# A change to a kernel

A Trainium2 kernel in Tile for eight cores. Each change is traced through the code before it is run; then its result is given, and at the end why.

## The inputs

From the reference program:

~~~python
D_MODEL = 2048
BATCH = 1
SEQ = 256
DEPTH = 2
HEAD_DIM = 128
N_MIX_HEADS = D_MODEL // HEAD_DIM
A_HEADS = 3 * N_MIX_HEADS // 4
A_WIDTH = A_HEADS * HEAD_DIM
B_GROUPS = N_MIX_HEADS - A_HEADS
B_GROUP_DIM = HEAD_DIM
B_WIDTH = B_GROUPS * B_GROUP_DIM
EVEN_IN_WIDTH = 3 * A_WIDTH + B_WIDTH
DILATED_CONFIGS = ((128, 1), (512, 4), (2048, 16))
C_HEADS = D_MODEL // (2 * HEAD_DIM)
C_QK_WIDTH = C_HEADS * 2 * HEAD_DIM
C_V_DIM = 2 * HEAD_DIM
ODD_IN_WIDTH = 2 * C_QK_WIDTH + C_HEADS * C_V_DIM
D_FF = 4 * D_MODEL
NUM_BUCKETS = 32
MAX_DISTANCE = 1024
BIAS_HEADS = A_HEADS + C_HEADS
Q_BLOCK = 128
NORM_EPS = 1e-6
NEG_INF = -1e30
N_EVEN = (DEPTH + 1) // 2
N_ODD = DEPTH // 2
kernel_name = "hybrid_dilated_fourier_diffattn_encoder"
_drawn_inputs = setup_float32
def setup_float32(seed: int = 0) -> dict:
    key = jax.random.key(0)
    ks = jax.random.split(key, 20)
    f32 = jnp.float32
    nrm = lambda k, shape, s: jax.random.normal(k, shape, f32) * s
    return {
        'x': nrm(ks[0], (BATCH, SEQ, D_MODEL), 1.0),
        'norm_mix_g': 1.0 + nrm(ks[1], (DEPTH, D_MODEL), 0.02),
        'norm_ffn_g': 1.0 + nrm(ks[2], (DEPTH, D_MODEL), 0.02),
        'norm_final_g': 1.0 + nrm(ks[3], (D_MODEL,), 0.02),
        'rel_bias_table': nrm(ks[4], (NUM_BUCKETS, BIAS_HEADS), 0.3),
        'w_in_even': nrm(ks[5], (N_EVEN, D_MODEL, EVEN_IN_WIDTH), D_MODEL ** -0.5),
        'w_fnet': nrm(ks[6], (N_EVEN, B_GROUPS, B_GROUP_DIM, B_GROUP_DIM), B_GROUP_DIM ** -0.5),
        'w_out_even': nrm(ks[7], (N_EVEN, D_MODEL, D_MODEL), D_MODEL ** -0.5),
        'w_qkv_odd': nrm(ks[8], (N_ODD, D_MODEL, ODD_IN_WIDTH), D_MODEL ** -0.5),
        'lambda_q1': nrm(ks[9], (N_ODD, HEAD_DIM), 0.1),
        'lambda_k1': nrm(ks[10], (N_ODD, HEAD_DIM), 0.1),
        'lambda_q2': nrm(ks[11], (N_ODD, HEAD_DIM), 0.1),
        'lambda_k2': nrm(ks[12], (N_ODD, HEAD_DIM), 0.1),
        'subln_g': 1.0 + nrm(ks[13], (N_ODD, C_V_DIM), 0.02),
        'w_out_odd': nrm(ks[14], (N_ODD, D_MODEL, D_MODEL), D_MODEL ** -0.5),
        'w_ff1': nrm(ks[15], (DEPTH, D_MODEL, D_FF), D_MODEL ** -0.5),
        'w_ff2': nrm(ks[16], (DEPTH, D_FF, D_MODEL), 0.5 * D_FF ** -0.5),
    }
def setup_float32(seed=0):
    import zlib
    import numpy as np
    out = dict(_drawn_inputs(seed))
    spreads = {}
    factors = {'norm_mix_g': 3.287,
     'norm_ffn_g': 3.589,
     'norm_final_g': 8.68,
     'lambda_q1': 3.092,
     'subln_g': 35.814,
     'lambda_q2': 3.531}
    for name, (base, spread) in spreads.items():
        noise = np.random.default_rng([zlib.crc32(name.encode()), seed]).standard_normal(out[name].shape)
        drawn = base * np.exp(spread * noise) if base else spread * noise
        out[name] = __import__('jax').numpy.asarray(drawn.astype(out[name].dtype))
    for name, factor in factors.items():
        out[name] = (out[name] * factor).astype(out[name].dtype)
    return out
def setup_inputs():
    return {k: jnp.asarray(v).astype(jnp.bfloat16) for k, v in setup_float32(0).items()}
~~~

## The kernel

This version passes the check below. Parts that the changes do not touch are left out, as marked.

~~~python
import math
import ml_dtypes
import numpy as np
import concourse.bass as bass
from concourse import mybir
BF = mybir.dt.bfloat16
F32 = mybir.dt.float32
HF = mybir.dt.float16
AF = mybir.ActivationFunctionType
OP = mybir.AluOpType
AX = mybir.AxisListType.X
D = 2048
EPS = 1e-6
GS = 16.0
FS = 4.0
# ... lines 16 to 20 left out
def input_shard_spec():
    return {
        "w_fnet": (None, ("core_a", "core_b"), None, None),
        "w_out_even": (None, None, ALL),
        "w_out_odd": (None, None, ALL),
        "w_ff1": (None, None, ALL),
        "w_ff2": (None, ALL, None),
    }
def _bucket(rel):
    half, exact = 16, 8
    n = np.abs(rel)
    nf = np.maximum(n, 1).astype(np.float32)
    large = exact + (np.log(nf / np.float32(exact)) / np.float32(math.log(1024 / exact)) * np.float32(half - exact)).astype(np.int32)
    large = np.minimum(large, half - 1)
    return np.where(rel > 0, half, 0) + np.where(n < exact, n, large)
def _consts():
    bf = ml_dtypes.bfloat16
    y = np.arange(512)
    rel = y - 255
    onehot = np.zeros((32, 512), np.float32)
    valid = y <= 510
    onehot[_bucket(rel)[valid], y[valid]] = 1.0
    cnt = (np.abs(rel) <= 64).astype(int) + (rel % 4 == 0) + (rel % 16 == 0)
    lnc = np.where(cnt > 0, np.log(np.maximum(cnt, 1)), -1e30).astype(np.float32)
    lnc[511] = 0.0
    s = np.arange(256)
    ang = 2 * np.pi * np.outer(s, s) / 256
    cs = np.cos(ang).reshape(2, 128, 256).transpose(1, 0, 2).reshape(128, 512)
    sn = np.sin(ang).reshape(2, 128, 256).transpose(1, 0, 2).reshape(128, 512)
    c = np.arange(128)
    angc = 2 * np.pi * np.outer(c, c) / 128
    cc = np.cos(angc)
# ... lines 53 to 69 stand in the diff
    w_in = ins["w_in_even"][0]
    w_qkv = ins["w_qkv_odd"][0]
    SYNC = mybir.DependencyInfo(mybir.DependencyClass.Sync, mybir.DependencyReason.DATA)
    from contextlib import ExitStack
    with ExitStack() as es:
        es.enter_context(nc.allow_non_contiguous_dma(reason="small loads"))
        W = es.enter_context(tc.sbuf_pool(name="W", bufs=1))
        A = es.enter_context(tc.sbuf_pool(name="A", bufs=1))
        PP = es.enter_context(tc.psum_pool(name="P", bufs=8))
        es.enter_context(tc.manual_schedule(engines={mybir.EngineType.PE}))
        DP = es.enter_context(tc.tile_pool(name="DR", bufs=1, space=bass.MemoryType.DRAM))
        def bank(dt=F32):
            n = 512 if dt == F32 else 1024
            return PP.tile([128, n], dt, name="bank", tag="bank")
        zer = A.tile([128, 128], HF, name="zer")
        nc.vector.memset(zer[:], 0.0)
        zer4 = A.tile([128, 512], HF, name="zer4")
        nc.gpsimd.memset(zer4[:], 0.0)
        def zb(n):
            bs = [bank() for _ in range(n)]
            for b in bs:
                nc.tensor.matmul(b[:], zer[:], zer4[:], start=True, stop=False, skip_group_check=True)
            return bs
        def mma(out, lhsT, rhs, stop):
            nc.tensor.matmul(out, lhsT, rhs, start=False, stop=stop, skip_group_check=True)
        bulk = []
        def bulk_dma(out, in_, depth=4):
            d = nc.sync.dma_start(out=out, in_=in_)
            if len(bulk) >= depth:
                tc.add_manual_dep(d.ins, bulk[-depth].ins.name, SYNC, reason="bulk depth")
            bulk.append(d)
            return d
# ... lines 102 to 118 stand in the diff
        wv = W.tile([128, 16, 256], BF, name="wv", tag="wv")
        w_in_v = w_in.rearrange("(k p) c -> p k c", p=128)
        col0 = nc.s_assert_within(pp * 384 + hh * 256, 0, 1408)
# ... lines 122 to 135 stand in the diff
        tabc = A.tile([32, 3], BF, name="tabc")
        tab = ins["rel_bias_table"]
# ... lines 138 to 148 stand in the diff
        nc.gpsimd.dma_start(out=rows[4:6, :], in_=ins["norm_ffn_g"][1, bass.ds(gpid * 256, 256)].rearrange("(k p) -> k p", p=128))
        nc.gpsimd.dma_start(out=rows[6:8, :], in_=ins["norm_final_g"][bass.ds(gpid * 256, 256)].rearrange("(k p) -> k p", p=128))
        nc.gpsimd.dma_start(out=rows[8:10, :], in_=ins["subln_g"][0].rearrange("(k p) -> k p", p=128))
        for i, nm in enumerate(("lambda_q1", "lambda_q2", "lambda_k1", "lambda_k2")):
# ... lines 153 to 170 stand in the diff
        nc.vector.memset(mhalf[:], -0.5)
        warm = bank()
# ... lines 173 to 192 stand in the diff
                    nc.vector.tensor_scalar(xT[:, kk, :], tp[:, k * 256:(k + 1) * 256], gm0[:, kk:kk + 1], None, op0=OP.mult)
                else:
                    nc.scalar.activation(xT[:, kk, :], tp[:, k * 256:(k + 1) * 256], AF.Copy, scale=gm0[:, kk:kk + 1])
        def ssq_x(kq):
            cs_ = slice(kq * 512, (kq + 1) * 512)
            nc.scalar.activation(junk[:], xs[:, 0, cs_], AF.Square, accum_out=ssqp[:, 0, kq:kq + 1])
            nc.vector.scalar_tensor_tensor(junk2[:], xs[:, 1, cs_], 1.0, xs[:, 1, cs_], op0=OP.mult, op1=OP.mult, accum_out=ssqp[:, 1, kq:kq + 1])
        b1, b2, bv = zb(3)
        def proj_qk(kq):
            for (dst, wt, c0) in ((b1[:, 0:256], wq1, 0), (b1[:, 256:512], wk, 0), (b2[:, 0:256], wq2, 0), (b2[:, 256:512], wk, 128)):
                for k in range(kq * 4, kq * 4 + 4):
                    mma(dst, wt[:, k, c0:c0 + 128], xT[:, k, :], k == 15)
        def proj_v(kq):
# ... lines 206 to 214 stand in the diff
        proj_qk(1)
        ssq_x(2)
        transpose_x(3)
        proj_qk(2)
        ssq_x(3)
        nc.vector.tensor_reduce(ssq0[:].rearrange("p (t o) -> p t o", o=1), ssqp[:], axis=AX, op=OP.add)
        def rstd_of(ssum, nm):
            ms = A.tile([128, 2], F32, name="ms" + nm)
            nc.vector.tensor_scalar(ms[:], ssum, 1.0 / (D * GS * GS), EPS / (GS * GS), op0=OP.mult, op1=OP.add)
            r = A.tile([128, 2], F32, name="r" + nm)
            nc.gpsimd.tensor_tensor(r[:], ms[:], mhalf[:], op=OP.pow)
            return r
# ... lines 227 to 233 stand in the diff
            R = A.tile([128, 256], F32, name="R" + nm, tag="Rrep")
            nc.vector.tensor_copy(R[:], b[:, 0:256])
# ... lines 236 to 253 stand in the diff
        nc.tensor.matmul(fw[:, 128:256], csin, wf[:], start=True, stop=True)
        wcs = A.tile([128, 256], HF, name="wcs")
        nc.vector.tensor_scalar(wcs[:], fw[:, 0:256], math.sqrt(128.0) / math.sqrt(256.0 * 128.0), None, op0=OP.mult)
        xres = A.tile([128, 2, 256], F32, name="xres")
        gc = A.tile([128, 14], F32, name="gc")
        nlam = A.tile([128, 1], F32, name="nlam")
# ... lines 260 to 266 stand in the diff
            nc.vector.tensor_tensor(lp[:], gc[:, 10:12], gc[:, 12:14], op=OP.mult)
            lps = bank()
            nc.tensor.matmul(lps[:, 0:2], onesf[:], lp[:], start=True, stop=True)
            le = A.tile([128, 2], F32, name="le")
            nc.scalar.activation(le[:], lps[:, 0:2], AF.Exp)
            nc.vector.tensor_tensor(nlam[:], le[:, 1:2], le[:, 0:1], op=OP.subtract)
            nc.vector.tensor_scalar(nlam[:], nlam[:], -LAM_INIT, None, op0=OP.add)
            nc.vector.tensor_scalar(gsub[:], gc[:, 8:10], 1.0 - LAM_INIT, None, op0=OP.mult)
# ... lines 275 to 281 stand in the diff
                inc = cc.remote_dma_broadcast_einops(out, in_, remote_sem=cc.sems[0], repeat="R p f -> S p R f")
                cc.wait_inc(cc.sems[0], inc, acquire=[out])
        def alltoall(out, in_, stream):
            with tc.collective(replica_groups=GROUPS, shared_outs=[out], sems=1, stream=stream) as cc:
                inc = cc.remote_dma_broadcast_einops(out, in_, remote_sem=cc.sems[0], rearrange="R P S F -> S P R F")
                cc.wait_inc(cc.sems[0], inc, acquire=[out])
        def load_wout(name):
            w = W.tile([128, 16, 256], BF, name="wout", tag="wout")
            v = ins[name][0].rearrange("(k p) c -> p k c", p=128)
            for j in range(4):
                bulk_dma(w[:, j * 4:(j + 1) * 4, :], v[:, j * 4:(j + 1) * 4, :])
            return w
        def load_ff1(l):
            ts = {}
            v = ins["w_ff1"][l].rearrange("(r cb p) c -> cb p r c", cb=2, p=128)
            for cb in range(2):
                for j in range(8):
                    t = W.tile([128, 1024], BF, name=f"f1_{cb}_{j}", tag=f"f1_{cb}_{j}")
                    bulk_dma(t[:], v[cb, :, j, :])
                    ts[cb, j] = t
            return ts
        def load_ff2(l):
            ts = []
            v = ins["w_ff2"][l].rearrange("(k p) c -> p k c", p=128)
            for j in range(8):
                t = W.tile([128, 2048], BF, name=f"f2_{j}", tag=f"f2_{j}")
                for hf in range(2):
                    bulk_dma(t[:, hf * 1024:(hf + 1) * 1024], v[:, j, hf * 1024:(hf + 1) * 1024])
                ts.append(t)
            return ts
        wout0 = load_wout("w_out_even")
        ff1_0 = load_ff1(0)
# ... lines 314 to 322 stand in the diff
            nc.vector.tensor_reduce(nm_[:], S[:].rearrange("p (t k) -> p t k", t=2), axis=AX, op=OP.max, negate=True)
            p = A.tile([128, 2, 256], HF, name="p" + nm)
            s = A.tile([128, 2], F32, name="s" + nm)
            for t in range(2):
                nc.scalar.activation(p[:, t, :], S[:, t * 256:(t + 1) * 256], AF.Exp, bias=nm_[:, t:t + 1], accum_out=s[:, t:t + 1])
            rs = A.tile([128, 2], F32, name="rs" + nm)
            nc.vector.reciprocal(rs[:], s[:])
            if mul is not None:
# ... lines 331 to 337 stand in the diff
            b = bank() if n == 1 else zb(1)[0]
            for jb in range(2):
                for t in range(2):
                    for i, (p, dg) in enumerate(parts):
                        o = b[:, jb * 256 + t * 128:jb * 256 + (t + 1) * 128]
                        if n == 1:
                            nc.tensor.matmul(o, p[:, t, jb * 128:(jb + 1) * 128], dg[:, t, :], start=True, stop=True)
                        else:
                            mma(o, p[:, t, jb * 128:(jb + 1) * 128], dg[:, t, :], i == n - 1)
            pT = A.tile([128, 2, 256], HF, name="pT" + nm)
            nc.vector.tensor_copy(pT[:, 0, :], b[:, 0:256])
            nc.scalar.copy(pT[:, 1, :], b[:, 256:512])
            return pT
        def qk_evac(b, R, nm):
            q = A.tile([128, 256], HF, name="q" + nm)
            k = A.tile([128, 256], HF, name="k" + nm)
            nc.vector.scalar_tensor_tensor(q[:], b[:, 0:256], QSCALE, R[:], op0=OP.mult, op1=OP.mult)
            nc.vector.tensor_tensor(k[:], b[:, 256:512], R[:], op=OP.mult)
            return q, k
        def v_evac(b, r, nm):
            v = A.tile([128, 2, 256], HF, name="v" + nm)
            for t in range(2):
                nc.scalar.activation(v[:, t, :], b[:, t * 256:(t + 1) * 256], AF.Copy, scale=r[:, t:t + 1])
            return v
        q1, k1 = qk_evac(b1, R0, "a")
        q2, k2 = qk_evac(b2, R0, "b")
        proj_v(0)
        S1 = logits(0, q1, k1[:])
        p1, d1 = softmax(S1, "a")
        S2 = logits(1, q2, k2[:])
        p2, d2 = softmax(S2, "b")
        proj_v(1)
        fa_ = bank()
        for t in range(2):
            nc.tensor.matmul(fa_[:, t * 256:(t + 1) * 256], q2[:, t * 128:(t + 1) * 128], wcs[:], start=True, stop=True)
        fas = A.tile([128, 2, 256], HF, name="fas")
        nc.scalar.copy(fas[:].rearrange("p a b -> p (a b)"), fa_[:])
        proj_v(2)
# ... lines 376 to 387 stand in the diff
            nc.tensor.matmul(o1[:, 0:256], v0[:, jb, 0:128], pT1[:, jb, :], start=(jb == 0), stop=(jb == 1))
        nc.scalar.copy(so[0][:], o1[:, 0:256])
        gather(go[0][:], so[0][:], "a")
        obs = A.tile([128, 256], F32, name="obs")
        nc.vector.tensor_scalar(obs[:], ob[:, 0:256], hsel[:, 0:1], None, op0=OP.mult)
        pT2 = transposed([(p2, d2)], "b")
        o2 = bank()
        for jb in range(2):
            nc.tensor.matmul(o2[:, 0:256], v0[:, jb, 128:256], pT2[:, jb, :], start=(jb == 0), stop=(jb == 1))
        nc.vector.scalar_tensor_tensor(so[1][:], o2[:, 0:256], hsel[:, 1:2], obs[:], op0=OP.mult, op1=OP.add)
        gather(go[1][:], so[1][:], "b")
        wq1v = w_qkv.rearrange("(r cb p) c -> cb p r c", cb=2, p=128)
        wqkv1 = {}
        def load_qkv1():
            wqkv1["q"] = W.tile([128, 16, 256], BF, name="w1q", tag="wk")
            wqkv1["k"] = W.tile([128, 16, 256], BF, name="w1k", tag="wv")
            wqkv1["v", 0] = W.tile([128, 8, 256], BF, name="w1v0", tag="wq1")
            wqkv1["v", 1] = W.tile([128, 8, 256], BF, name="w1v1", tag="wq2")
            for cb in range(2):
                for s3, nm in enumerate(("q", "k", "v")):
                    for jh in range(2):
                        if nm == "v":
                            dst = wqkv1["v", cb][:, jh * 4:(jh + 1) * 4, :]
# ... lines 411 to 417 stand in the diff
                nc.vector.tensor_scalar(xg[:, cb, :], xres[:, cb, :], gc[:, gcol + cb:gcol + cb + 1], None, op0=OP.mult)
            return xg
        def residual(cb, ps, gcol, nm, xg):
            g = gc[:, gcol + cb:gcol + cb + 1]
            sx = A.tile([128, 256], HF, name=f"sx{nm}{cb}", tag=f"sx{cb}")
            nc.vector.scalar_tensor_tensor(sx[:], ps, g, xg[:, cb, :], op0=OP.mult, op1=OP.add)
            nc.vector.tensor_tensor(xres[:, cb, :], ps, xres[:, cb, :], op=OP.add)
            sq = A.tile([128, 256], BF, name=f"sq{nm}{cb}", tag=f"sq{cb}")
            nc.scalar.activation(sq[:], xres[:, cb, :], AF.Square)
            return sx, sq
        def ssq_mm(sqb, cb, sq):
            for t in range(2):
                nc.tensor.matmul(sqb[:, cb * 2 + t:cb * 2 + t + 1], sq[:, t * 128:(t + 1) * 128], onesb[:], start=True, stop=True)
        def ssq_gather(sqb, nm):
            s4 = A.tile([128, 4], F32, name="s4" + nm)
            nc.vector.tensor_copy(s4[:], sqb[:, 0:4])
            g4 = A.tile([128, 8, 4], F32, name="g4" + nm)
            gather(g4[:], s4[:], "s")
            ss = A.tile([128, 2], F32, name="ss" + nm)
            nc.vector.tensor_reduce(ss[:].rearrange("p (t o) -> p t o", o=1), g4[:].rearrange("p r (c t) -> p t (r c)", t=2), axis=AX, op=OP.add)
            return rstd_of(ss[:], nm)
        def reduce_sum(rc):
            b = bank()
            for t in range(2):
# ... lines 442 to 448 stand in the diff
            n = len(tiles)
            for i0 in range(0, n, 8):
                for cb in range(2):
                    for i in range(i0, i0 + 8):
                        kt, ap = tiles[i]
                        nc.tensor.matmul(banks[cb][:, 0:256], wo[:, kt, cb * 128:(cb + 1) * 128], ap, start=(i == 0), stop=(i == n - 1))
                    if i0 + 8 == n:
                        sx, sq = residual(cb, banks[cb][:, 0:256], gcol, nm, xg)
                        gather(gx[cb][:], sx[:], "ab"[cb])
                        sqs.append(sq)
            sqb = bank()
            for cb in range(2):
                ssq_mm(sqb, cb, sqs[cb])
            r = ssq_gather(sqb, nm)
            fb = zb(4)
            for cb in range(2):
                for m in range(8):
# ... lines 466 to 471 stand in the diff
                rl = A.tile([128, 512], F32, name=f"rl{l}{i}", tag=f"rl{i % 2}")
                for z in range(2):
# ... lines 474 to 500 stand in the diff
                return 3 * p_ + 2 * h_
            return 12 + p_ if h_ else 3 * p_ + 1
        tl = [(row_tile(r, w_), go[w_][:, r, :]) for w_ in range(2) for r in range(8)]
        keep = {}
        def half0(rc):
            keep["xg"] = scaled_residual(2, "b")
# ... lines 507 to 513 stand in the diff
        ff2_1 = load_ff2(1)
        bq0, bq1, bv1 = zb(3)
        bq = (bq0, bq1)
        def qk_part(cb, c, which):
            nm, off = (("q", 0), ("k", 256))[which]
            for j in range(8):
                mma(bq[c][:, off:off + 256], wqkv1[nm][:, cb * 8 + j, c * 128:(c + 1) * 128], gx[cb][:, j, :], cb == 1 and j == 7)
        def v_part(cb, t):
            for j in range(8):
                mma(bv1[:, t * 256:(t + 1) * 256], gx[cb][:, j, t * 128:(t + 1) * 128], wqkv1["v", cb][:, j, :], cb == 1 and j == 7)
        sqb = bank()
        ssq_mm(sqb, 0, keep["sq"])
        qk_part(0, 0, 0)
        qk_part(0, 0, 1)
        qk_part(0, 1, 0)
        b = reduce_sum(rc1)
        sx, sq = residual(1, b[:, 0:256], 2, "b", keep["xg"])
        gather(gx[1][:], sx[:], "b")
        qk_part(0, 1, 1)
        ssq_mm(sqb, 1, sq)
# ... lines 534 to 542 stand in the diff
        S = logits(2, q, k[:])
        pd0 = softmax(S, "10")
        q, k = qk_evac(bq[1], R1, "11")
        v_part(1, 0)
        S = logits(2, q, k[:])
        pd1 = softmax(S, "11", nlam[:])
        v_part(1, 1)
        v1 = v_evac(bv1, r2_, "1")
        aT = transposed([pd0, pd1], "1")
        ot = bank()
# ... lines 553 to 602 stand in the diff
~~~

## The check

Each version is built for the chip and then run in the instruction-level simulator with its race detector on. The run must end, and the outputs must be finite and agree with the reference within bounds. A version can fail by a data race, a semaphore race, a deadlock, NaN or inf, wrong values, a read of memory that it has not written, or a refusal by the build. The simulator fills memory that was never written with NaN and refuses most reads of bytes that still belong to an earlier tile. Tile gives a tile its slot at its first write; tiles of one tag take their slots in the order in which the code first writes them, while other ready work may be reordered; a deadlock over slots is found when the kernel is built.

## Change 1, to the kernel above

~~~diff
--- before.py
+++ after.py
@@ -53,17 +53,18 @@
     sc = -np.sin(angc)
     ident = np.eye(128)
     flip = np.eye(128)[::-1]
-    big = np.concatenate([ident, flip, cc, sc, cs, sn], axis=1).astype(np.float16)
+    big = np.concatenate([ident, cc, sc, cs, sn], axis=1).astype(np.float16)
+    idfl = np.concatenate([ident, flip], axis=1).astype(bf)
     hsel = np.zeros((2, 128, 2), np.float32)
     hsel[0, :, 1] = 1.0
     hsel[1, :, 0] = 1.0
-    return big, onehot.astype(bf), np.stack([lnc, lnc]).astype(np.float32), hsel
+    return big, idfl, onehot.astype(bf), np.stack([lnc, lnc]).astype(np.float32), hsel
 def kernel(tc, ins, outs):
     nc = tc.nc
-    big_np, onehot_np, lnc_np, hsel_np = _consts()
+    big_np, idfl_np, onehot_np, lnc_np, hsel_np = _consts()
     big_d = nc.inline_tensor(big_np, name="bigc")
     oneh_d = nc.inline_tensor(onehot_np, name="onehc")
-    identb_d = nc.inline_tensor(np.eye(128).astype(ml_dtypes.bfloat16), name="identc")
+    idfl_d = nc.inline_tensor(idfl_np, name="idflc")
     lnc_d = nc.inline_tensor(lnc_np, name="lncc")
     hsel_d = nc.inline_tensor(hsel_np, name="hselc")
     x = ins["x"][0]
@@ -102,17 +103,24 @@
         xs = A.tile([128, 2, 2048], BF, name="xs", tag="xs")
         xv = x.rearrange("(t p) c -> p t c", p=128)
         def load_x(kq):
-            nc.sync.dma_start(out=xs[:, :, kq * 512:(kq + 1) * 512], in_=xv[:, :, kq * 512:(kq + 1) * 512])
-        load_x(0)
-        identb = A.tile([128, 128], BF, name="identb")
-        nc.scalar.dma_start(out=identb[:], in_=identb_d[:])
-        rows0 = A.tile([16, 128], BF, name="rows0")
-        nc.scalar.dma_start(out=rows0[:], in_=ins["norm_mix_g"][0].rearrange("(k p) -> k p", p=128))
-        load_x(1)
+            (nc.scalar if kq < 2 else nc.sync).dma_start(out=xs[:, :, kq * 512:(kq + 1) * 512], in_=xv[:, :, kq * 512:(kq + 1) * 512])
         pid = nc.sync.partition_id()
         hh = nc.sync.snap(pid & 1)
         pp = nc.sync.snap(pid >> 1)
         hp = nc.sync.snap(hh * pp)
+        load_x(0)
+        idfl = A.tile([128, 256], BF, name="idfl")
+        nc.scalar.dma_start(out=idfl[:], in_=idfl_d[:])
+        identb = idfl[:, 0:128]
+        flip = idfl[:, 128:256]
+        rows0 = A.tile([16, 128], BF, name="rows0")
+        nc.scalar.dma_start(out=rows0[:], in_=ins["norm_mix_g"][0].rearrange("(k p) -> k p", p=128))
+        load_x(1)
+        oneh = A.tile([32, 512], BF, name="oneh")
+        nc.scalar.dma_start(out=oneh[:], in_=oneh_d[:])
+        lnc = A.tile([3, 512], F32, name="lnc")
+        nc.vector.memset(lnc[:], 0.0)
+        nc.scalar.dma_start(out=lnc[0:2, :], in_=lnc_d[:])
         wq1 = W.tile([128, 16, 128], BF, name="wq1", tag="wq1")
         wq2 = W.tile([128, 16, 128], BF, name="wq2", tag="wq2")
         wk = W.tile([128, 16, 256], BF, name="wk", tag="wk")
@@ -122,14 +130,14 @@
         colq2 = nc.s_assert_within(pp * 384 + 128 + hh * 4480 - hp * 256, 0, 4992)
         for j in range(4):
             ks = slice(j * 4, j * 4 + 4)
-            bulk_dma(wq1[:, ks, :], w_in_v[:, ks, bass.ds(col0, 128)], 8)
-            bulk_dma(wk[:, ks, :], w_in_v[:, ks, bass.ds(col0 + 1536, 256)], 8)
-            bulk_dma(wq2[:, ks, :], w_in_v[:, ks, bass.ds(colq2, 128)], 8)
+            bulk_dma(wq1[:, ks, :], w_in_v[:, ks, bass.ds(col0, 128)], 6)
+            bulk_dma(wk[:, ks, :], w_in_v[:, ks, bass.ds(col0 + 1536, 256)], 6)
+            bulk_dma(wq2[:, ks, :], w_in_v[:, ks, bass.ds(colq2, 128)], 6)
             if j < 2:
                 load_x(j + 2)
         for j in range(4):
             ks = slice(j * 4, j * 4 + 4)
-            bulk_dma(wv[:, ks, :], w_in_v[:, ks, bass.ds(col0 + 3072, 256)], 8)
+            bulk_dma(wv[:, ks, :], w_in_v[:, ks, bass.ds(col0 + 3072, 256)], 4)
         gpid = nc.gpsimd.partition_id()
         ghh = nc.gpsimd.snap(gpid & 1)
         gpp = nc.gpsimd.snap(gpid >> 1)
@@ -138,11 +146,8 @@
         nc.gpsimd.dma_start(out=tabc[:, 0:1], in_=tab[:, bass.ds(gpid + gpp + ghh, 1)])
         nc.gpsimd.dma_start(out=tabc[:, 1:2], in_=tab[:, bass.ds(gpp * 3 + 1, 1)])
         nc.gpsimd.dma_start(out=tabc[:, 2:3], in_=tab[:, bass.ds(gpid + 12, 1)])
-        oneh = A.tile([32, 512], BF, name="oneh")
-        nc.scalar.dma_start(out=oneh[:], in_=oneh_d[:])
-        lnc = A.tile([3, 512], F32, name="lnc")
-        nc.vector.memset(lnc[:], 0.0)
-        nc.scalar.dma_start(out=lnc[0:2, :], in_=lnc_d[:])
+        wf = A.tile([128, 128], BF, name="wf")
+        nc.gpsimd.dma_start(out=wf[:], in_=ins["w_fnet"][0, 0])
         rows = A.tile([14, 128], BF, name="rows")
         nc.gpsimd.dma_start(out=rows[0:2, :], in_=ins["norm_ffn_g"][0, bass.ds(gpid * 256, 256)].rearrange("(k p) -> k p", p=128))
         nc.gpsimd.dma_start(out=rows[2:4, :], in_=ins["norm_mix_g"][1, bass.ds(gpid * 256, 256)].rearrange("(k p) -> k p", p=128))
@@ -153,18 +158,18 @@
             nc.gpsimd.dma_start(out=rows[10 + i:11 + i, :], in_=ins[nm][:])
         hsel = A.tile([128, 2], F32, name="hsel")
         nc.gpsimd.dma_start(out=hsel[:], in_=hsel_d[bass.ds(ghh, 1), :, :].rearrange("a p c -> p (a c)"))
-        wf = A.tile([128, 128], BF, name="wf")
-        nc.gpsimd.dma_start(out=wf[:], in_=ins["w_fnet"][0, 0])
-        big = A.tile([128, 1536], HF, name="big")
+        gfr = A.tile([128, 256], BF, name="gfr")
+        nc.gpsimd.dma_start(out=gfr[:], in_=ins["norm_final_g"][bass.ds(gpid * 256, 256)].partition_broadcast(128))
+        big = A.tile([128, 1408], HF, name="big")
         bulk_dma(big[:], big_d[:])
         xo = A.tile([128, 2, 256], BF, name="xo")
         bulk_dma(xo[:], xv[:, :, bass.ds(pid * 256, 256)])
         ident = big[:, 0:128]
-        flip = big[:, 128:256]
-        ccos = big[:, 256:384]
-        csin = big[:, 384:512]
+        ccos = big[:, 128:256]
+        csin = big[:, 256:384]
         onesb = A.tile([128, 1], BF, name="onesb")
         nc.vector.memset(onesb[:], 1.0)
+        identf = A.tile([128, 128], F32, name="identf")
         onesf = A.tile([128, 128], F32, name="onesf")
         nc.vector.memset(onesf[:], 1.0)
         mhalf = A.tile([128, 2], F32, name="mhalf")
@@ -173,20 +178,21 @@
         for i in range(28):
             nc.tensor.matmul(warm[:, 0:128], zer[:], zer[:, 0:128], start=True, stop=True)
         gm0 = A.tile([128, 16], F32, name="gm0")
+        nc.gpsimd.tensor_copy(identf[:], identb)
         rp0 = bank(BF)
-        nc.tensor.transpose(rp0[:, 0:16], rows0[:], identb[0:16, 0:16])
+        nc.tensor.transpose(rp0[:, 0:16], rows0[:], idfl[0:16, 0:16])
         nc.vector.tensor_scalar(gm0[:], rp0[:, 0:16], 1.0 / GS, None, op0=OP.mult)
         ssq0 = A.tile([128, 2], F32, name="ssq0")
         ssqp = A.tile([128, 2, 4], F32, name="ssqp")
         xT = A.tile([128, 16, 256], HF, name="xT")
-        junk = A.tile([128, 512], BF, name="junk")
+        junk = A.tile([128, 512], BF, name="junk", tag="ojk")
         junk2 = A.tile([128, 512], BF, name="junk2")
         def transpose_x(kq):
             tp = bank(BF)
             for k in range(4):
                 for t in range(2):
                     kk = kq * 4 + k
-                    nc.tensor.transpose(tp[:, k * 256 + t * 128:k * 256 + (t + 1) * 128], xs[:, t, kk * 128:(kk + 1) * 128], identb[:])
+                    nc.tensor.transpose(tp[:, k * 256 + t * 128:k * 256 + (t + 1) * 128], xs[:, t, kk * 128:(kk + 1) * 128], identb)
             for k in range(4):
                 kk = kq * 4 + k
                 if k % 2 == 0:
@@ -206,9 +212,22 @@
             for t in range(2):
                 for k in range(kq * 4, kq * 4 + 4):
                     mma(bv[:, t * 256:(t + 1) * 256], xT[:, k, t * 128:(t + 1) * 128], wv[:, k, :], k == 15)
+        toep = A.tile([128, 3, 2, 256], BF, name="toep")
+        def bias_tables():
+            fps = bank()
+            nc.tensor.matmul(fps[0:3, :], tabc[:], oneh[:], start=True, stop=True)
+            fsb = A.tile([3, 512], BF, name="fsb")
+            nc.vector.tensor_tensor(fsb[:], fps[0:3, :], lnc[:], op=OP.add)
+            fd = DP.tile([3, 512], BF, name="fd")
+            nc.scalar.dma_start(out=fd[:], in_=fsb[:])
+            fa = fd[:]
+            for hd in range(3):
+                src = bass.AP(tensor=fa.tensor, offset=fa.offset + hd * 512, ap=[[1, 128], [128, 2], [1, 256]])
+                nc.scalar.dma_start(out=toep[:, hd], in_=src)
         transpose_x(0)
         transpose_x(1)
         ssq_x(0)
+        bias_tables()
         proj_qk(0)
         ssq_x(1)
         transpose_x(2)
@@ -227,7 +246,7 @@
         def rep_of(r, nm):
             dg = A.tile([128, 2, 128], F32, name="dg" + nm, tag="dg")
             for t in range(2):
-                nc.vector.tensor_scalar(dg[:, t, :], ident, r[:, t:t + 1], None, op0=OP.mult)
+                nc.vector.tensor_scalar(dg[:, t, :], identb, r[:, t:t + 1], None, op0=OP.mult)
             b = bank()
             for t in range(2):
                 nc.tensor.matmul(b[:, t * 128:(t + 1) * 128], onesf[:], dg[:, t, :], start=True, stop=True)
@@ -236,18 +255,6 @@
             return R
         r0 = rstd_of(ssq0[:], "0")
         R0 = rep_of(r0, "0")
-        fps = bank()
-        nc.tensor.matmul(fps[0:3, :], tabc[:], oneh[:], start=True, stop=True)
-        fsb = A.tile([3, 512], BF, name="fsb")
-        nc.vector.tensor_tensor(fsb[:], fps[0:3, :], lnc[:], op=OP.add)
-        fd = DP.tile([3, 512], BF, name="fd")
-        nc.gpsimd.dma_start(out=fd[:], in_=fsb[:])
-        toep = A.tile([128, 3, 2, 256], BF, name="toep")
-        fa = fd[:]
-        for hd in range(3):
-            for t in range(2):
-                src = bass.AP(tensor=fa.tensor, offset=fa.offset + hd * 512 + 128 - 128 * t, ap=[[1, 128], [1, 256]])
-                nc.gpsimd.dma_start(out=toep[:, hd, t, :], in_=src)
         proj_qk(3)
         fw = bank()
         nc.tensor.matmul(fw[:, 0:128], ccos, wf[:], start=True, stop=True)
@@ -260,7 +267,7 @@
         gsub = A.tile([128, 2], F32, name="gsub")
         def small_consts():
             rp = bank(BF)
-            nc.tensor.transpose(rp[:, 0:14], rows[:], identb[0:14, 0:14])
+            nc.tensor.transpose(rp[:, 0:14], rows[:], idfl[0:14, 0:14])
             nc.vector.tensor_copy(gc[:], rp[:, 0:14])
             nc.vector.tensor_scalar(gc[:, 0:8], gc[:, 0:8], 1.0 / GS, None, op0=OP.mult)
             lp = A.tile([128, 2], F32, name="lp")
@@ -275,7 +282,7 @@
             rb = bank(BF)
             for cb in range(2):
                 for t in range(2):
-                    nc.tensor.transpose(rb[:, cb * 256 + t * 128:cb * 256 + (t + 1) * 128], xo[:, t, cb * 128:(cb + 1) * 128], identb[:])
+                    nc.tensor.transpose(rb[:, cb * 256 + t * 128:cb * 256 + (t + 1) * 128], xo[:, t, cb * 128:(cb + 1) * 128], identb)
             nc.vector.tensor_copy(xres[:].rearrange("p a b -> p (a b)"), rb[:, 0:512])
         def gather(out, in_, stream):
             with tc.collective(replica_groups=GROUPS, shared_outs=[out], sems=1, stream=stream) as cc:
@@ -314,9 +321,9 @@
         ff2_0 = load_ff2(0)
         def logits(hd, qT, kT):
             S = bank()
-            nc.tensor.matmul(S[:], flip, toep[:, hd].rearrange("p t c -> p (t c)"), start=True, stop=False, skip_group_check=True)
-            for t in range(2):
-                mma(S[:, t * 256:(t + 1) * 256], qT[:, t * 128:(t + 1) * 128], kT, True)
+            for t in range(2):
+                nc.tensor.matmul(S[:, t * 256:(t + 1) * 256], flip, toep[:, hd, 1 - t, :], start=True, stop=False)
+                nc.tensor.matmul(S[:, t * 256:(t + 1) * 256], qT[:, t * 128:(t + 1) * 128], kT, start=False, stop=True)
             return S
         def softmax(S, nm, mul=None):
             nm_ = A.tile([128, 2], F32, name="nm" + nm)
@@ -331,7 +338,7 @@
                 nc.vector.tensor_scalar(rs[:], rs[:], mul, None, op0=OP.mult)
             dg = A.tile([128, 2, 128], HF, name="dgs" + nm)
             for t in range(2):
-                nc.vector.tensor_scalar(dg[:, t, :], ident, rs[:, t:t + 1], None, op0=OP.mult)
+                nc.vector.tensor_scalar(dg[:, t, :], identb, rs[:, t:t + 1], None, op0=OP.mult)
             return p, dg
         def transposed(parts, nm):
             n = len(parts)
@@ -376,12 +383,12 @@
         proj_v(3)
         v0 = v_evac(bv, r0, "0")
         small_consts()
-        so = [A.tile([128, 256], HF, name=f"so{i}") for i in range(2)]
+        so = [A.tile([128, 256], HF, name=f"so{i}", tag=f"so{i}") for i in range(2)]
         go = [A.tile([128, 8, 256], HF, name=f"go{i}", tag=f"go{i}") for i in range(2)]
         pT1 = transposed([(p1, d1)], "a")
         ob = bank()
         for i, (t, tr) in enumerate(((0, 0), (0, 1), (1, 0), (1, 1))):
-            off = 512 + tr * 512 + t * 256
+            off = 384 + tr * 512 + t * 256
             nc.tensor.matmul(ob[:, 0:256], fas[:, t, tr * 128:(tr + 1) * 128], big[:, off:off + 256], start=(i == 0), stop=(i == 3))
         o1 = bank()
         for jb in range(2):
@@ -411,7 +418,7 @@
                         else:
                             dst = wqkv1[nm][:, cb * 8 + jh * 4:cb * 8 + (jh + 1) * 4, :]
                         bulk_dma(dst, wq1v[cb, :, jh * 4:(jh + 1) * 4, bass.ds(pid * 256 + s3 * 2048, 256)])
-        gx = [A.tile([128, 8, 256], HF, name=f"gx{i}") for i in range(2)]
+        gx = [A.tile([128, 8, 256], HF, name=f"gx{i}", tag=f"gx{i}") for i in range(2)]
         def scaled_residual(gcol, nm):
             xg = A.tile([128, 2, 256], F32, name=f"xg{nm}", tag="xg")
             for cb in range(2):
@@ -442,7 +449,7 @@
                 for r in range(8):
                     nc.tensor.matmul(b[:, t * 128:(t + 1) * 128], rc[:, r, t * 128:(t + 1) * 128], ident, start=(r == 0), stop=(r == 7))
             return b
-        def proj_and_ffn(l, wo, tiles, gcol, w1, w2, nm, at_half):
+        def proj_and_ff1(l, wo, tiles, gcol, w1, nm, between):
             xg = scaled_residual(gcol, nm)
             banks = [bank(), bank()]
             sqs = []
@@ -466,6 +473,7 @@
                     for j in range(8):
                         mma(fb[m // 2][:, (m % 2) * 256:(m % 2 + 1) * 256], w1[cb, j][:, m * 128:(m + 1) * 128], gx[cb][:, j, :], cb == 1 and j == 7)
                     if cb == 0 and m == 7:
+                        between()
                         R = rep_of(r, "f" + nm)
             ffT = A.tile([128, 8, 256], HF, name=f"ffT{l}", tag="ffT")
             for i in range(4):
@@ -474,27 +482,48 @@
                     zs = slice(z * 256, (z + 1) * 256)
                     nc.vector.scalar_tensor_tensor(rl[:, zs], fb[i][:, zs], 0.0, R[:], op0=OP.max, op1=OP.mult)
                 nc.scalar.activation(ffT[:, 2 * i:2 * i + 2, :].rearrange("p a b -> p (a b)"), rl[:], AF.Square, scale=1.0 / FS)
+            return ffT
+        def ff2_chunk(ffT, w2, t, g, snd, view):
+            b = bank()
+            for ft in range(8):
+                nc.tensor.matmul(b[:], ffT[:, ft, t * 128:(t + 1) * 128], view(w2[ft][:], g), start=(ft == 0), stop=(ft == 7))
+            if g % 2 == 0:
+                nc.scalar.activation(snd, view(b[:], None), AF.Copy, scale=FS * FS)
+            else:
+                nc.vector.tensor_scalar(snd, view(b[:], None), FS * FS, None, op0=OP.mult)
+        def ff2_by_columns(ffT, w2, at_half):
             recv = []
             for cb in range(2):
-                snd = A.tile([128, 8, 256], HF, name=f"snd{l}{cb}", tag=f"snd{cb}")
+                def view(ap, g):
+                    if g is None:
+                        return ap.rearrange("p (r b) -> p r b", r=4)
+                    return ap.rearrange("p (r c b) -> p r c b", r=8, c=2)[:, g * 4:(g + 1) * 4, cb, :]
+                snd = A.tile([128, 8, 256], HF, name=f"snd{cb}", tag=f"snd{cb}")
                 for t in range(2):
                     for g in range(2):
-                        b = bank()
-                        for ft in range(8):
-                            rhs = w2[ft][:].rearrange("p (r c b) -> p r c b", r=8, c=2)[:, g * 4:(g + 1) * 4, cb, :]
-                            nc.tensor.matmul(b[:].rearrange("p (r b) -> p r b", r=4), ffT[:, ft, t * 128:(t + 1) * 128], rhs, start=(ft == 0), stop=(ft == 7))
-                        dst = snd[:, g * 4:(g + 1) * 4, t * 128:(t + 1) * 128]
-                        src = b[:].rearrange("p (r b) -> p r b", r=4)
-                        if g == 0:
-                            nc.scalar.activation(dst, src, AF.Copy, scale=FS * FS)
-                        else:
-                            nc.vector.tensor_scalar(dst, src, FS * FS, None, op0=OP.mult)
+                        ff2_chunk(ffT, w2, t, g, snd[:, g * 4:(g + 1) * 4, t * 128:(t + 1) * 128], view)
                     if cb == 1 and t == 0:
                         at_half(recv[0])
-                rc = A.tile([128, 8, 256], HF, name=f"rc{l}{cb}", tag=f"rc{cb}")
+                rc = A.tile([128, 8, 256], HF, name=f"rc{cb}", tag=f"rc{cb}")
                 alltoall(rc[:], snd[:], "ab"[cb])
                 recv.append(rc)
             return recv[1]
+        def ff2_by_tokens(ffT, w2, part):
+            recv = []
+            for t in range(2):
+                def view(ap, g):
+                    if g is None:
+                        return ap
+                    return ap[:, g * 512:(g + 1) * 512]
+                snd = A.tile([128, 8, 256], HF, name=f"snt{t}", tag=f"snd{t}")
+                for g in range(4):
+                    ff2_chunk(ffT, w2, t, g, snd[:, g * 2:(g + 1) * 2, :].rearrange("p r b -> p (r b)"), view)
+                    if t == 1 and g == 1:
+                        part(0, recv[0])
+                rc = A.tile([128, 8, 256], HF, name=f"rct{t}", tag=f"rc{t}")
+                alltoall(rc[:], snd[:], "ab"[t])
+                recv.append(rc)
+            part(1, recv[1])
         def row_tile(r, which):
             p_, h_ = r // 2, r % 2
             if which == 0:
@@ -507,7 +536,8 @@
             b = reduce_sum(rc)
             sx, keep["sq"] = residual(0, b[:, 0:256], 2, "b", keep["xg"])
             gather(gx[0][:], sx[:], "a")
-        rc1 = proj_and_ffn(0, wout0, tl, 0, ff1_0, ff2_0, "a", half0)
+        ffT = proj_and_ff1(0, wout0, tl, 0, ff1_0, "a", lambda: None)
+        rc1 = ff2_by_columns(ffT, ff2_0, half0)
         load_qkv1()
         wout1 = load_wout("w_out_odd")
         ff1_1 = load_ff1(1)
@@ -534,9 +564,9 @@
         r2_ = ssq_gather(sqb, "b")
         v_part(0, 0)
         v_part(0, 1)
-        R1 = rep_of(r2_, "b")
         qk_part(1, 0, 0)
         qk_part(1, 0, 1)
+        R1 = rep_of(r2_, "b")
         q, k = qk_evac(bq[0], R1, "10")
         qk_part(1, 1, 0)
         qk_part(1, 1, 1)
@@ -553,50 +583,60 @@
         for t in range(2):
             for jb in range(2):
                 nc.tensor.matmul(ot[:, t * 256:(t + 1) * 256], aT[:, jb, t * 128:(t + 1) * 128], v1[:, jb, :], start=(jb == 0), stop=(jb == 1))
-        ojk = A.tile([128, 512], BF, name="ojk")
+        ojk = A.tile([128, 512], BF, name="ojk", tag="ojk")
         osq = A.tile([128, 2], F32, name="osq")
+        on = A.tile([128, 2, 256], HF, name="on")
+        nc.vector.tensor_copy(on[:].rearrange("p a b -> p (a b)"), ot[:])
         for t in range(2):
             nc.scalar.activation(ojk[:, t * 256:(t + 1) * 256], ot[:, t * 256:(t + 1) * 256], AF.Square, accum_out=osq[:, t:t + 1])
         oms = A.tile([128, 2], F32, name="oms")
         nc.vector.tensor_scalar(oms[:], osq[:], 1.0 / 256, EPS, op0=OP.mult, op1=OP.add)
         ors = A.tile([128, 2], F32, name="ors")
         nc.gpsimd.tensor_tensor(ors[:], oms[:], mhalf[:], op=OP.pow)
-        on = A.tile([128, 2, 256], HF, name="on")
-        nc.vector.tensor_scalar(on[:, 0, :], ot[:, 0:256], ors[:, 0:1], None, op0=OP.mult)
-        nc.scalar.activation(on[:, 1, :], ot[:, 256:512], AF.Copy, scale=ors[:, 1:2])
-        oT = bank(HF)
-        so1 = [A.tile([128, 256], HF, name=f"so1{i}") for i in range(2)]
+        od = A.tile([128, 2, 128], HF, name="od")
+        for t in range(2):
+            nc.vector.tensor_scalar(od[:, t, :], identb, ors[:, t:t + 1], None, op0=OP.mult)
+        so1 = [A.tile([128, 256], HF, name=f"so1{i}", tag=f"so{i}") for i in range(2)]
         go1 = [A.tile([128, 8, 256], HF, name=f"go1{i}", tag=f"go{i}") for i in range(2)]
+        oT = [bank(), bank()]
         for e in range(2):
             for t in range(2):
-                nc.tensor.transpose(oT[:, e * 256 + t * 128:e * 256 + (t + 1) * 128], on[:, t, e * 128:(e + 1) * 128], ident)
-        nc.vector.tensor_scalar(so1[0][:], oT[:, 0:256], gsub[:, 0:1], None, op0=OP.mult)
-        nc.scalar.activation(so1[1][:], oT[:, 256:512], AF.Copy, scale=gsub[:, 1:2])
+                nc.tensor.matmul(oT[e][:, t * 128:(t + 1) * 128], on[:, t, e * 128:(e + 1) * 128], od[:, t, :], start=True, stop=True)
+        nc.vector.tensor_scalar(so1[0][:], oT[0][:, 0:256], gsub[:, 0:1], None, op0=OP.mult)
+        nc.scalar.activation(so1[1][:], oT[1][:, 0:256], AF.Copy, scale=gsub[:, 1:2])
         for e in range(2):
             gather(go1[e][:], so1[e][:], "ab"[e])
         tl = [(2 * r + e, go1[e][:, r, :]) for e in range(2) for r in range(8)]
-        gf = [A.tile([128, 8, 256], HF, name=f"gf{i}", tag=f"go{i}") for i in range(2)]
-        def final_part(cb, rc, xg):
-            b = reduce_sum(rc)
-            sx, sq = residual(cb, b[:, 0:256], 6, "d", xg)
-            tb = bank(HF)
-            for t in range(2):
-                nc.tensor.transpose(tb[:, t * 128:(t + 1) * 128], sx[:, t * 128:(t + 1) * 128], ident)
-            st = A.tile([128, 256], HF, name=f"st{cb}")
-            nc.scalar.copy(st[:], tb[:, 0:256])
-            gather(gf[cb][:], st[:], "ab"[cb])
-            return sq
-        def half1(rc):
-            keep["xg"] = scaled_residual(6, "d")
-            keep["sq"] = final_part(0, rc, keep["xg"])
-        rc1 = proj_and_ffn(1, wout1, tl, 4, ff1_1, ff2_1, "c", half1)
-        sqb = bank()
-        ssq_mm(sqb, 0, keep["sq"])
-        sq = final_part(1, rc1, keep["xg"])
-        ssq_mm(sqb, 1, sq)
-        rf = ssq_gather(sqb, "d")
-        fin = A.tile([128, 2, 8, 2, 128], BF, name="fin", tag="xs")
-        for t in range(2):
-            for cb in range(2):
-                nc.vector.tensor_scalar(fin[:, t, :, cb, :], gf[cb][:, :, t * 128:(t + 1) * 128], rf[:, t:t + 1], None, op0=OP.mult)
-            nc.sync.dma_start(out=outs[0][0][t * 128:(t + 1) * 128, :], in_=fin[:, t].rearrange("p r c b -> p (r c b)"))
+        xtok = A.tile([128, 2, 256], F32, name="xtok")
+        def token_major_residual():
+            for t in range(2):
+                b = bank()
+                for cb in range(2):
+                    nc.tensor.matmul(b[:, cb * 128:(cb + 1) * 128], xres[:, cb, t * 128:(t + 1) * 128], identf[:], start=True, stop=True)
+                nc.scalar.copy(xtok[:, t, :], b[:, 0:256])
+        ffT = proj_and_ff1(1, wout1, tl, 4, ff1_1, "c", token_major_residual)
+        fin = A.tile([128, 2, 2048], BF, name="fin", tag="xs")
+        out = outs[0][0]
+        def final_part(t, rc):
+            b = bank()
+            for r in range(8):
+                nc.tensor.matmul(b[:, 0:256], ident, rc[:, r, :], start=(r == 0), stop=(r == 7))
+            xf = A.tile([128, 256], F32, name=f"xf{t}", tag=f"xf{t}")
+            nc.vector.tensor_tensor(xf[:], b[:, 0:256], xtok[:, t, :], op=OP.add)
+            st = A.tile([128, 258], HF, name=f"st{t}")
+            fj = A.tile([128, 256], BF, name=f"fj{t}", tag="ojk")
+            nc.scalar.activation(fj[:], xf[:], AF.Square, accum_out=st[:, 256:258].bitcast(F32))
+            nc.vector.scalar_tensor_tensor(st[:, 0:256], xf[:], 1.0 / GS, gfr[:], op0=OP.mult, op1=OP.mult)
+            gf = A.tile([128, 8, 258], HF, name=f"gf{t}", tag=f"gx{t}")
+            gather(gf[:], st[:], "ab"[t])
+            ss = A.tile([128, 1], F32, name=f"ssf{t}")
+            nc.vector.tensor_reduce(ss[:], gf[:, :, 256:258].bitcast(F32).rearrange("p r o -> p (r o)"), axis=AX, op=OP.add)
+            ms = A.tile([128, 1], F32, name=f"msf{t}")
+            nc.vector.tensor_scalar(ms[:], ss[:], 1.0 / (D * GS * GS), EPS / (GS * GS), op0=OP.mult, op1=OP.add)
+            rf = A.tile([128, 1], F32, name=f"rf{t}")
+            nc.gpsimd.tensor_tensor(rf[:], ms[:], mhalf[:, 0:1], op=OP.pow)
+            for hf in range(2):
+                cs_ = slice(hf * 1024, (hf + 1) * 1024)
+                nc.vector.tensor_scalar(fin[:, t, cs_].rearrange("p (r c) -> p r c", r=4), gf[:, hf * 4:(hf + 1) * 4, 0:256], rf[:], None, op0=OP.mult)
+                nc.sync.dma_start(out=out[t * 128:(t + 1) * 128, cs_], in_=fin[:, t, cs_])
+        ff2_by_tokens(ffT, ff2_1, final_part)
~~~

### Trace

1. Hunks in order.
 - `_consts`: `big` loses `flip` (1408 columns); new bf16 `idfl` = [ident, flip]; five values returned.
 - Loads: `xs` quarters 0 and 1, `idfl`, `oneh`, `lnc` go on the scalar queue; bulk depths become 6 and 4.
 - `wf` moves; new `gfr`, `identf`; `junk` takes tag `ojk`.
 - `bias_tables()` becomes a function, called earlier, with a three-dim `toep` DMA.
 - `rep_of` and `softmax` use `identb`; `logits` uses two groups per bank.
 - Tags `so{i}`, `gx{i}`; Fourier offset 384.
 - `proj_and_ffn` is split into `proj_and_ff1`, `ff2_chunk`, `ff2_by_columns`, `ff2_by_tokens`.
 - `rep_of(r2_)` moves after two `qk_part` calls.
 - Odd-layer norm goes through `od`; the final stage becomes token-major, with the sum of squares packed into `st`.

2. Constants. 128+128+128+512+512 = 1408, equal to the tile. `ccos` is 128:256, `csin` 256:384. The offset `384 + tr*512 + t*256` gives 384, 896, 640, 1152 for (0,0), (0,1), (1,0), (1,1); the last ends at 1408. The return order matches the unpacking.

3. Names. `identb` is now an AP, so is any old `identb[...]` left? The transposes pass `identb` bare, and the small ones use `idfl[0:16, 0:16]` and `idfl[0:14, 0:14]`, whose first 128 columns are the identity. `flip` is an AP set before `logits`. `hh`, `pp`, `hp` are still snapped before `col0`.

4. Toeplitz table. Old `toep[p,hd,t,c]` = f[hd*512 + 128 - 128t + p + c]. New, from `ap=[[1, 128], [128, 2], [1, 256]]`, index t' gives f[hd*512 + 128t' + p + c], so t' = 1-t, and `logits` reads `toep[:, hd, 1 - t, :]`. The highest offset is 127+128+255 = 510, inside 512. The DRAM source has no partition rule; the SBUF side steps partitions in dim 0 only. The AP keeps `fa.tensor`, so the read of `fd` is tied to its write.

5. Does the second `start=True` in `logits` break the first half? PE order is t=0 start, t=0 stop, t=1 start, t=1 stop. The PSUM page of the Trainium skill says `first_mm` clears bits over the bank, not data; group 0 has already finished, and its columns are not written again. Both operands of the first matmul are bf16, of the second fp16, all adding in fp32.

6. Early `bias_tables`: can the banks lock up? First writes: `warm`, `rp0`, `b1`, `b2`, `bv`, tp(0), tp(1), `fps` are the eight slots; tp(2) takes the ninth turn. `warm` has no reader and `rp0` needs only `gm0`. `fps` waits for the `tabc` and `oneh` loads, neither of which waits on PE. Its evacuation needs `lnc`, memset on VectorE before its DMA. Row 2 of `lnc` comes from that memset. No cycle forms.

7. Bulk depth. With depth 6 or 4, `bulk[-depth]` is an earlier DMA on the same queue, so each dependency points backwards.

8. Tag reuse. `ojk` runs `junk`, `ojk`, `fj0`, `fj1`: `junk` ends at `ssq_x(3)`, and `ojk` is only written. `so{i}`: the even gathers are long finished before `so1` is written. `gx{t}`: `gf[0]` is first written in `part(0)`, after `ff1` of layer 1 has read `gx[0]` and `gx[1]`. The slot is the maximum, 8*258*2 = 4128 bytes. The gather names it in `shared_outs` and `acquire`. `snd{t}` and `rc{t}`: `rc1` of layer 0 is last read by `reduce_sum(rc1)`, well before the second layer's `ff2_by_tokens`. `fin` holds 4096 elements, as `xs` did.

9. `ff2_by_columns`. `view(w2, g)` is [128,4,128], and the evacuation has [128,4,128] on both sides. The matmul output is now `b[:]`, [128,512], where it had been viewed as `p r b`. 4*128 = 512 contiguous fp32 fill one bank and the element order is the same. Would the builder insist on equal ranks? The Trainium skill does not say; the hardware operands are legal. `recv[0]` exists when cb=1, t=0 calls `at_half`.

10. `ff2_by_tokens`. For t=0, g=0..3, `snd[:, 2g:2g+2, :]` flattens to 512 columns and matches `ap[:, g*512:(g+1)*512]`; the last ends at 2048 and slot 8. Slot S holds core S's 256 columns. At t=1, g=1 `part(0, recv[0])` runs with `recv` of length 1. After t=1, `recv[1]` is used. The all-to-all gives `rc[p, R, col]`; `ident` as stationary sums over R into [token, column].

11. Residual. `token_major_residual` takes `xres[:, cb, t*128:...]` as stationary (K column, M token) with `identf`, giving [token, column] at cb*128. It is called at cb=0, m=7, after both `residual` calls; nothing changes `xres` afterwards. Both operands are fp32. `identf` is written by GpSimd from SBUF, a legal read. Banks: `banks` 2, `sqb`, four of `zb(4)`, then b(t=0) is the eighth; b(t=1) reuses `banks[0]`, freed by `residual`, and the `rep_of` bank reuses `banks[1]`.

12. Odd norm. `on` is the raw `ot`; `on.T @ od` scales column token by `ors`, the diagonal product replacing scale-then-transpose. `ors` is at most 1e3 by EPS, within fp16. The VectorE and ScalarE reads of `ot` share a bank; Tile serializes them.

13. Final scale. `st[:, 0:256]` = xf*g/16, with `gfr` holding g unscaled; `rf` = (ss/(D*256) + EPS/256)^-0.5 = 16*rstd. The sum runs over eight cores of 256 columns, 2048. `fin` columns for hf=1 come from r=4..7, to 1024:2048, matching.

14. Packed fp32. Columns 256:258 start at byte 512, a multiple of 4; the gathered row is 516 bytes, 129 words, so the fp32 view steps 129 and stays aligned. `p r o -> p (r o)` merges a size-1 dim, leaving [128,8]. ScalarE writes the sum and VectorE the rest; together they cover all 258 columns before the gather. Might the fp32 bits, seen as fp16, be NaN? The low half can have an all-ones exponent in about one value of 32. Only the remote DMA moves them under that dtype, without arithmetic; the arithmetic readers take 0:256 as fp16 and 256:258 as fp32. Whether the simulator tests values moved by a DMA is not on the lines, so this stays a risk.

15. Space, per partition, padded to 32 bytes. W: 4096*2 + 8192*3 + 32768*2 = 98304. A, large tiles: 8192 each for `xs`, `xT`, `go`, `snd`, `rc` = 40960; `gx` 2*4128 = 8256; `ffT` and `rl` 8192; `p` 4096, `dgs` 2048, `pT` 3072, q and k 4096, `v` 2048; `toep` 3072; `big` 2816; `lnc`, `xres`, `xg`, `xtok`, `xf` 10240; eleven of 1024 (`zer4`, `oneh`, `xo`, `ojk`, `junk2`, `fsb`, `dg`, `Rrep`, `fas`, `obs`, `on`) 11264; `so`, `sx`, `sq` 3072; `st` 1088; `idfl`, `gfr`, `identf`, `onesf`, `wcs`, `od` 3072; four of 256 1024. That is 108416; the small tiles add about 2000. The total is near 208720, below about 212,800.

16. Moved `rep_of(r2_, "b")`: `qk_part(1, 0, …)` needs only `gx[1]`, and `qk_evac` follows `R1`. No read precedes its writer.

17. Weighing. No fault is certain. The riskiest new access is the packed sum in `st[:, 256:258].bitcast(F32)`; it is closed for values by the matching fp32 read `gf[:, :, 256:258].bitcast(F32)`, and a finiteness test on the DMA is the leftover risk. Next comes the output rank in `ff2_chunk`. The forecast is that the version passes.

Verdict before the run: it passes the check (chance of passing: 70 in 100).

### Result

The version produced NaN or inf.

~~~text
concourse.bass_interp.WorkerFailure: Worker process crashed during simulation: 1 (exit code 1), 2 (exit code 1), 3 (exit code 1), 4 (exit code 1), 5 (exit code 1), 6 (exit code 1), 7 (exit code 1), 8 (exit code 1)
Worker 1 raised bass_rust.NonfiniteError: st0_1658 has 6 nan elements, 0.018168604651162792%
(The other workers' errors are in this exception's `raised`, and on stderr.)
~~~

## Trying a fix

Step 14 raised this fault and left it as a risk: the message's `st0` has 128*258 = 33024 fp16 elements, and 6 are 0.01817 percent. The float sums in `st[:, 256:258].bitcast(F32)`, tested as fp16, give them. The shared tiles need a type in which both parts are finite.

~~~diff
--- before.py
+++ after.py
@@ -624,12 +624,12 @@
             xf = A.tile([128, 256], F32, name=f"xf{t}", tag=f"xf{t}")
             nc.vector.tensor_tensor(xf[:], b[:, 0:256], xtok[:, t, :], op=OP.add)
-            st = A.tile([128, 258], HF, name=f"st{t}")
+            st = A.tile([128, 129], F32, name=f"st{t}")
             fj = A.tile([128, 256], BF, name=f"fj{t}", tag="ojk")
-            nc.scalar.activation(fj[:], xf[:], AF.Square, accum_out=st[:, 256:258].bitcast(F32))
-            nc.vector.scalar_tensor_tensor(st[:, 0:256], xf[:], 1.0 / GS, gfr[:], op0=OP.mult, op1=OP.mult)
-            gf = A.tile([128, 8, 258], HF, name=f"gf{t}", tag=f"gx{t}")
+            nc.scalar.activation(fj[:], xf[:], AF.Square, accum_out=st[:, 128:129])
+            nc.vector.scalar_tensor_tensor(st[:, 0:128].bitcast(HF), xf[:], 1.0 / GS, gfr[:], op0=OP.mult, op1=OP.mult)
+            gf = A.tile([128, 8, 129], F32, name=f"gf{t}", tag=f"gx{t}")
             gather(gf[:], st[:], "ab"[t])
             ss = A.tile([128, 1], F32, name=f"ssf{t}")
-            nc.vector.tensor_reduce(ss[:], gf[:, :, 256:258].bitcast(F32).rearrange("p r o -> p (r o)"), axis=AX, op=OP.add)
+            nc.vector.tensor_reduce(ss[:], gf[:, :, 128:129].rearrange("p r o -> p (r o)"), axis=AX, op=OP.add)
             ms = A.tile([128, 1], F32, name=f"msf{t}")
             nc.vector.tensor_scalar(ms[:], ss[:], 1.0 / (D * GS * GS), EPS / (GS * GS), op0=OP.mult, op1=OP.add)
@@ -638,5 +638,5 @@
             for hf in range(2):
                 cs_ = slice(hf * 1024, (hf + 1) * 1024)
-                nc.vector.tensor_scalar(fin[:, t, cs_].rearrange("p (r c) -> p r c", r=4), gf[:, hf * 4:(hf + 1) * 4, 0:256], rf[:], None, op0=OP.mult)
+                nc.vector.tensor_scalar(fin[:, t, cs_].rearrange("p (r c) -> p r c", r=4), gf[:, hf * 4:(hf + 1) * 4, 0:128].bitcast(HF), rf[:], None, op0=OP.mult)
                 nc.sync.dma_start(out=out[t * 128:(t + 1) * 128, cs_], in_=fin[:, t, cs_])
         ff2_by_tokens(ffT, ff2_1, final_part)
~~~

A pair of finite fp16 values viewed as fp32 cannot have an all-ones exponent, since those eight bits include the upper value's whole fp16 exponent. The sums are finite fp32. Rows stay 516 bytes and `gf` 4128, so no space is added. The new risk is the `bitcast(HF)` of a slice, three-dimensional for `gf`, and a later fault after the final gather. Both seem small. Chance of passing: 86 in 100.

The patched version passed the check.

The run confirms that fp32 tiles with fp16 views build, stay finite and agree with the reference; the patched version was not run on a chip. The patch only quiets the check: the same bytes lie at the same offsets of `st` and `gf`, and the same 516 bytes per row travel. It gives up no part of the change and no overlap. The printed code shows no other packed tile.

## Why change 1 failed

The message names the tile and not the access; its percentage is of all 33024 elements, and the only printed access that takes all of `st` as fp16 is `gather(gf[:], st[:], "ab"[t])`. The rule that follows is that a tile's elements must be finite under the dtype they are tested as, even where no arithmetic reads them so. Before the change the sums travelled alone, from fp32 `s4` to fp32 `g4`, and fp16 tiles held only fp16 values.

Only the checker objects. On a chip (not run) the bytes would arrive unchanged: source and destination share a dtype, so by the Trainium skill's DMA page there is no cast, and the arithmetic reads use the right views.

The trace in hindsight. Step 14 found the mechanism and then left it: "Whether the simulator tests values moved by a DMA is not on the lines, so this stays a risk." The check lists NaN or inf as a failure of its own, apart from wrong values, so a test of intermediate values had to be reckoned with. The step also did not multiply out: with 128 sums whose low bits are spread evenly, the chance that no low half has exponent 31 is (31/32)^128, about 2% per tile, and there are two tiles on each of eight cores.

Step 17 then set "No fault is certain" and treated an event that is near-certain, given such a test, as a leftover. The fp32 read in `tensor_reduce` that it relied on protects the values, but not the gather, which takes all 258 columns as fp16.

The second doubt, the output rank in `ff2_chunk`, is unfounded: the patched version keeps those lines and passes.

To carry over. When a change packs fp32 values into a tile declared fp16, check every access that takes the whole tile under the declared dtype, copies included, and multiply the 1-in-32 chance of a non-finite low half by the number of values; declaring the tile fp32 and viewing the fp16 part avoids it.
